# A change to a kernel

A Trainium2 kernel in raw Bass for eight cores. Each change is traced through the code before it is run; then its result is given, and at the end why.

## The inputs

From the reference program:

~~~python
D_MODEL = 1024
BATCH = 8
SEQ = 8192
DEPTH = 1
MIX_WIDTH = D_MODEL
POOL_WIDTH = MIX_WIDTH // 2
POOL_WINDOWS = (2, 4, 8, 16)
N_POOL_GROUPS = len(POOL_WINDOWS)
POOL_GROUP = POOL_WIDTH // N_POOL_GROUPS
HGRN_WIDTH = MIX_WIDTH - POOL_WIDTH
HGRN_HEAD_DIM = 128
HGRN_HEADS = HGRN_WIDTH // HGRN_HEAD_DIM
CHUNK = 64
D_FF = 2816
EPS = 1e-6
IN_COLS = POOL_WIDTH + 5 * HGRN_WIDTH
kernel_name = "hybrid_pool_hgrn2_macaron_encoder"
def setup_inputs(seed: int = 0) -> dict:
    key = jax.random.key(seed)
    ks = jax.random.split(key, 20)
    f32 = jnp.float32
    def nrm(k, shape, fan_in):
        return jax.random.normal(k, shape, f32) * (fan_in ** -0.5)
    def gain(k, shape):
        return 1.0 + 0.02 * jax.random.normal(k, shape, f32)
    return {
        "x": jax.random.normal(ks[0], (BATCH, SEQ, D_MODEL), f32),
        "norm_ffn1": gain(ks[1], (DEPTH, D_MODEL)),
        "w_ffn1_gate": nrm(ks[2], (DEPTH, D_MODEL, D_FF), D_MODEL),
        "w_ffn1_up": nrm(ks[3], (DEPTH, D_MODEL, D_FF), D_MODEL),
        "w_ffn1_down": nrm(ks[4], (DEPTH, D_FF, D_MODEL), D_FF),
        "norm_mix": gain(ks[5], (DEPTH, D_MODEL)),
        "w_in": nrm(ks[6], (DEPTH, D_MODEL, IN_COLS), D_MODEL),
        "pool_w": nrm(ks[7], (DEPTH, N_POOL_GROUPS, POOL_GROUP, POOL_GROUP), POOL_GROUP),
        "pool_scale": gain(ks[8], (DEPTH, POOL_WIDTH)),
        "hgrn_lb": 0.1 * jax.random.normal(ks[9], (2, DEPTH + 1, HGRN_WIDTH), f32),
        "hgrn_gnorm": gain(ks[10], (DEPTH, HGRN_HEAD_DIM)),
        "w_out": nrm(ks[11], (DEPTH, MIX_WIDTH, D_MODEL), MIX_WIDTH),
        "norm_ffn2": gain(ks[12], (DEPTH, D_MODEL)),
        "w_ffn2_gate": nrm(ks[13], (DEPTH, D_MODEL, D_FF), D_MODEL),
        "w_ffn2_up": nrm(ks[14], (DEPTH, D_MODEL, D_FF), D_MODEL),
        "w_ffn2_down": nrm(ks[15], (DEPTH, D_FF, D_MODEL), D_FF),
        "norm_final": gain(ks[16], (D_MODEL,)),
    }
~~~

## The kernel

This version passes the check below. Parts that the changes do not touch are left out, as marked.

~~~python
import numpy as np
from contextlib import ExitStack
import concourse.bass as bass
import concourse.mybir as mybir
from concourse.bass_utils import run_bass_kernel_spmd
F32 = mybir.dt.float32
BF16 = mybir.dt.bfloat16
AF = mybir.ActivationFunctionType
ALU = mybir.AluOpType
D = 1024
DFF = 2816
NF = DFF // 128
NK = D // 128
SEQ = 8192
NCORES = 8
# ... lines 16 to 31 stand in the diff
        deps = []
        for k in r:
            x = self.lw.get(k)
            if x is not None:
                deps.append(x)
        for k in w:
            x = self.lw.get(k)
            if x is not None:
# ... lines 40 to 73 stand in the diff
            key = ("dma", op.dma) if op.dma is not None else ("eng", op.eng)
            need = {}
            for d_ in op.deps:
                if d_.val > need.get(d_.semkey, 0):
                    need[d_.semkey] = d_.val
            ws = []
            wd = waited.setdefault(op.eng, {})
            for sk, v in need.items():
                if wd.get(sk, 0) >= v:
                    continue
                wd[sk] = v
                ws.append((sk, v))
            op.waits = ws
            if op.needs_inc:
                cnt[key] = cnt.get(key, 0) + (16 if op.dma is not None else 1)
                op.semkey = key
                op.val = cnt[key]
        return list(cnt.keys())
    def emit(self, nc, es):
        keys = self.finalize()
# ... lines 94 to 100 left out
        def run(eng_name):
            def body(e):
                for op in per.get(eng_name, []):
                    for sk, v in op.waits:
                        e.wait_ge(sems[sk], v)
                    if op.fn is None:
                        continue
                    ins = op.fn(e)
                    if op.needs_inc:
                        ins.then_inc(sems[op.semkey], 16 if op.dma is not None else 1)
            return body
        block.sync(run("sp"))
        block.scalar(run("act"))
# ... lines 114 to 119 stand in the diff
    rc = np.zeros((3, 4, 128), np.float32)
    for g, w in enumerate(POOL_WINDOWS):
        full = np.zeros((Sv, Sv), np.float32)
        cnts = np.zeros(Sv, np.float32)
# ... lines 124 to 129 left out
        for var in range(3):
            c = var
            rc[var, g] = 1.0 / cnts[c * 128:(c + 1) * 128]
            for pos in range(3):
                sc = c + pos - 1
                if 0 <= sc < 3:
                    B[var, pos, g] = full[sc * 128:(sc + 1) * 128, c * 128:(c + 1) * 128]
    return B, rc
def _consts():
    ident = np.eye(128, dtype=np.float32)
# ... lines 140 to 144 left out
    scanm[:, 0::128] = 0.0
    B, rc = _pool_tables()
    Bl = np.ascontiguousarray(B.reshape(36, 128, 128).transpose(1, 0, 2)).reshape(128, 36 * 128)
    rcl = np.ascontiguousarray(rc.reshape(1, 12 * 128))
# ... lines 149 to 155 stand in the diff
        self.esz = 4 if dt == F32 else 2
        assert off % 4 == 0
        nb = (nelem * self.esz + 3) // 4 * 4
        assert off + nb <= ARENA_BYTES, ("arena overflow", off, nb)
        a = arena[:, off // 4:(off + nb) // 4]
        if dt != F32:
            a = a.bitcast(BF16)
        self.ap = a[:, 0:nelem]
    def pg(self, e0=0, n=None):
        if n is None:
            n = self.nelem - e0
        b0 = self.off + e0 * self.esz
        b1 = self.off + (e0 + n) * self.esz - 1
        return [("pg", i) for i in range(b0 // PAGE, b1 // PAGE + 1)]
class Carver:
    def __init__(self, arena, start, end=ARENA_BYTES):
        self.arena, self.off, self.end = arena, start, end
    def tile(self, nelem, dt):
        t = T_(self.arena, self.off, nelem, dt)
        nb = nelem * t.esz
# ... lines 176 to 182 stand in the diff
    nc = bass.Bass("TRN2", target_bir_lowering=False)
    def din(name, shape):
        return nc.dram_tensor(name, shape, F32, kind="ExternalInput").ap()
    skind = "ExternalOutput" if debug else "Internal"
    def dscr(name, shape, dt):
        return nc.dram_tensor(name, shape, dt, kind=skind).ap()
    x_d = din("x", [S, D])
    wg_d = [din("wg1", [D, DFF]), din("wg2", [D, DFF])]
    wu_d = [din("wu1", [D, DFF]), din("wu2", [D, DFF])]
    wd_d = [din("wd1", [DFF, D]), din("wd2", [DFF, D])]
    win_d = din("win", [D, 3072])
    wout_d = din("wout", [D, D])
    poolw_d = din("poolw", [4, 128, 128])
    nw_d = din("nw", [4, D])
# ... lines 197 to 199 left out
    ident_d = din("c_ident", [128, 128])
# ... lines 201 to 205 left out
    out_d = nc.dram_tensor("out", [S, D], F32, kind="ExternalOutput").ap()
    H_d = dscr("H", [S, D], F32)
    REC_d = [dscr("REC0", [NCH, 128, 1536], BF16), dscr("REC1", [NCH, 128, 1536], BF16)]
    VV_d = dscr("VV", [NCH, 128, 512], BF16)
# ... lines 210 to 221 stand in the diff
    EPS_AP = EPS_T[:]
    stt = sb("stt", [128, 64], F32)
    lbt = sb("lbt", [128, 16], F32)
# ... lines 225 to 383 stand in the diff
        WINv = WIN.ap.rearrange("p (k c) -> p k c", k=NK)
        srcv = win_d.rearrange("(k p) c -> p k c", p=128)
        for pc in range(6):
            wl = []
            for k in range(NK):
                wl += WIN.pg(k * 3072 + pc * 512, 512)
            P.add("pool", lambda e, pc=pc: e.dma_start(out=WINv[:, :, pc * 512:(pc + 1) * 512], in_=srcv[:, :, pc * 512:(pc + 1) * 512]),
                  w=wl, dma=("WIN", pc))
        nwt = cv.tile(D, F32)
        P.add("sp", lambda e: e.dma_start(out=nwt.ap, in_=nw_d[1:2, :].rearrange("a d -> (a d)").partition_broadcast(128)),
              w=nwt.pg() + [("nwt",)], dma=("nwt", "p2", 0))
# ... lines 395 to 411 left out
        ht = [cv.tile(D, F32) for _ in range(4)]
        xn = [cv.tile(D, BF16) for _ in range(2)]
# ... lines 414 to 416 left out
        qs = [[cv.tile(512, F32) for _ in range(4)] for _ in range(2)]
        RST = [cv.tile(4 * 1536, BF16) for _ in range(2)]
# ... lines 419 to 422 left out
        gtmp = [cv.tile(512, F32) for _ in range(2)]
        junk2 = cv.tile(D, BF16)
        NHT = 4
        def rst_pg(d, c, kk_, n):
            return RST[d].pg(((c * 3 + kk_) * 4 + n) * 128, 128)
        def load_h(b):
            for i in range(4):
# ... lines 430 to 436 stand in the diff
            return cnt[0]
        u = uT[0]
        uv = u.ap.rearrange("p (k t) -> p k t", k=NK)
        def norm_stage(b):
            tiles = [b * 4 + i for i in range(4)]
            for ti in tiles:
                xa, xs, col = ht[ti % NHT], xn[ti % 2], 8 + ti % 4
                sq = stt[:, col:col + 1]
                P.add("act", lambda e, xa=xa, sq=sq: e.activation(out=junk2.ap, in_=xa.ap, func=AF.Square, accum_out=sq),
                      r=xa.pg(), w=junk2.pg() + [("st", col)])
            for ti in tiles:
                col = 8 + ti % 4
                sq, rs = stt[:, col:col + 1], stt[:, 32 + col:33 + col]
# ... lines 450 to 453 left out
        def xn_op(ti):
            xa, xs, col = ht[ti % NHT], xn[ti % 2], 8 + ti % 4
            rs = stt[:, 32 + col:33 + col]
            P.add("dve", lambda e, xa=xa, xs=xs, rs=rs: e.scalar_tensor_tensor(out=xs.ap, in0=xa.ap, scalar=rs, in1=nwt.ap, op0=ALU.mult, op1=ALU.mult),
                  r=xa.pg() + [("st", 32 + col), ("nwt",)], w=xs.pg())
        def unit_T(b, i):
            ti = b * 4 + i
            xs = xn[ti % 2]
            bk = 6 + (ti % 2)
            pv = banks[bk][:].bitcast(BF16).rearrange("p (k t) -> p k t", k=NK)
# ... lines 464 to 466 left out
            wl = []
# ... lines 468 to 473 left out
        def unit_tok(b, c0, kind, i):
            bk = nb_() % 2
# ... lines 476 to 650 left out
    def phase3():
        cv = Carver(arena, OFF_WC)
# ... lines 653 to 674 left out
        NR = 4
# ... lines 676 to 682 left out
        hl = [cv.tile(D, F32) for _ in range(4)]
# ... lines 684 to 688 left out
        def run_dir(d):
            order = list(range(NCH)) if d == 0 else list(range(NCH - 1, -1, -1))
            fwd = (d == 0)
            P.add("pool", lambda e: e.memset(St.ap, 0.0), w=St.pg())
            bA = 0
# ... lines 694 to 697 left out
            def ld_rec(i):
                c = order[i]
                sl = i % NR
                P.add("sp", lambda e, c=c, sl=sl: e.dma_start(out=rec[sl].ap, in_=REC_d[d][c]),
                      r=[("dram", "REC%d" % d, c // 4)], w=rec[sl].pg(), dma=("rec", sl))
                P.add("sp", lambda e, c=c, sl=sl: e.dma_start(out=vv[sl].ap, in_=VV_d[c]),
                      r=[("dram", "VV", c // 4)], w=vv[sl].pg(), dma=("vv", sl))
            def ld_b(i):
                c = order[i]
                s3 = i % 3
                s4 = i % 4
                P.add("sp", lambda e, c=c, s3=s3: e.dma_start(out=obl[s3].ap, in_=OB_d[c]), r=[("dram", "OB", c)], w=obl[s3].pg(), dma=("obl", s3))
                P.add("sp", lambda e, c=c, s4=s4: e.dma_start(out=gl[s4].ap, in_=G_d[c]), r=[("dram", "G", c // 4)], w=gl[s4].pg(), dma=("gl", s4))
                lo, hi = max(c - 1, 0), min(c + 1, NCH - 1)
                zv = zl[s3].ap.rearrange("p (j f) -> p j f", j=3)
                P.add("sp", lambda e, lo=lo, hi=hi, c=c, zv=zv: e.dma_start(
                    out=zv[:, lo - c + 1:hi - c + 2, :], in_=Z_d[lo:hi + 1].rearrange("c p f -> p c f")),
                    r=[("dram", "Z", lo // 4), ("dram", "Z", hi // 4)], w=zl[s3].pg(), dma=("zl", s3))
            def ld_h(i):
# ... lines 717 to 723 stand in the diff
                vvv = vv[sl].ap.rearrange("p (n v) -> p n v", n=4)
                return sl, rv, vvv
            def A1_pe(i):
                sl, rv, vvv = views(i)
                pA = banks[bA][:].rearrange("p (n t) -> p n t", n=4)
                bS = bSs[i % 2]
                pS = banks[bS][:].rearrange("p (n t) -> p n t", n=4)
                for n in range(4):
                    P.add("pe", lambda e, pA=pA, rv=rv, n=n: e.matmul(pA[:, n, :], lhsT=rv[:, 1, n, :], rhs=rv[:, 0, n, :], start=True, stop=True),
                          r=rec[sl].pg(), w=BK(bA))
                for n in range(4):
                    P.add("pe", lambda e, pS=pS, rv=rv, vvv=vvv, n=n: e.matmul(pS[:, n, :], lhsT=rv[:, 2, n, :], rhs=vvv[:, n, :], start=True, stop=True),
                          r=rec[sl].pg() + vv[sl].pg(), w=BK(bS))
# ... lines 737 to 752 left out
            def A2_pso(i):
                c = order[i]
                sl, rv, vvv = views(i)
# ... lines 756 to 794 left out
            def PP1(i):
# ... lines 796 to 807 left out
                pl = pooledT[i % 2]
# ... lines 809 to 811 left out
            def PP2(i):
                pl = pooledT[i % 2]
# ... lines 814 to 832 left out
            def S6(i):
                c = order[i]
                s4 = i % 4
                mt = mixT[i % 3]
                mtv = mt.ap.rearrange("p (k t) -> p k t", k=NK)
                h = hl[s4]
                for half in range(2):
                    bk = 6 + half
                    for k in range(NK):
                        P.add("pe", lambda e, bk=bk, k=k, half=half, mtv=mtv: e.matmul(
                            banks[bk][:, :], lhsT=mtv[:, k, :], rhs=WOv[:, k, half * 512:(half + 1) * 512], start=(k == 0), stop=(k == NK - 1)),
                            r=mt.pg(k * 128, 128) + WO.pg(k * D + half * 512, 512), w=BK(bk))
                    hh = h.ap[:, half * 512:(half + 1) * 512]
# ... lines 846 to 852 stand in the diff
                ld_b(0)
            for k in range(-1, NCH + 4):
                if k >= 0 and ok(k + 3):
# ... lines 856 to 881 left out
                    A2_pso(k)
        if 3 in phases:
            run_dir(1)
# ... lines 885 to 903 stand in the diff
    return nc
def _prep_shared(inp):
    ident, maskf, maskb, scanm, Bl, rcl = _consts()
    f = lambda a: np.ascontiguousarray(np.asarray(a, dtype=np.float32))
    hl = f(inp["hgrn_lb"]).reshape(2, 2, 4, 128).transpose(3, 0, 1, 2).reshape(128, 16)
    psc = f(inp["pool_scale"]).reshape(4, 128).T
    nw = np.stack([f(inp["norm_ffn1"])[0], f(inp["norm_mix"])[0], f(inp["norm_ffn2"])[0], f(inp["norm_final"])], 0)
    return {
# ... lines 912 to 914 left out
        "nw": f(nw), "lbp": f(hl), "psc": f(psc), "gn": f(inp["hgrn_gnorm"]).reshape(1, 128),
        "c_ident": ident, "c_maskf": maskf, "c_maskb": maskb, "c_scanm": scanm, "c_bmat": Bl, "c_rc": rcl,
    }
_NC_CACHE = {}
def kernel(**inputs):
    x = np.asarray(inputs["x"], dtype=np.float32)
    B, S, _ = x.shape
    shared = _prep_shared(inputs)
    if S not in _NC_CACHE:
# ... lines 924 to 930 left out
    res = run_bass_kernel_spmd(nc, in_maps, core_ids=list(range(B)))
    return np.stack([np.asarray(r["out"], dtype=np.float32) for r in res.results], 0)
~~~

## The check

Each version is built for the chip and then run in the instruction-level simulator with its race detector on. The run must end, and the outputs must be finite and agree with the reference within bounds. A version can fail by a data race, a semaphore race, a deadlock, NaN or inf, wrong values, a read of memory that it has not written, or a refusal by the build. The simulator fills memory that was never written with NaN and refuses most reads of bytes that still belong to an earlier tile.

## Change 1, to the kernel above

~~~diff
--- before.py
+++ after.py
@@ -16,16 +16,26 @@
 EPS = 1e-6
 POOL_WINDOWS = (2, 4, 8, 16)
 class _Op:
-    __slots__ = ("eng", "fn", "deps", "dma", "needs_inc", "semkey", "val", "waits")
+    __slots__ = ("eng", "fn", "deps", "order", "dma", "needs_inc", "semkey", "val", "waits", "dur", "key", "kb", "seq", "left", "succ", "ready", "t0")
+LAT = 0.12
+DMA_LAT = 1.9
+DMA_RATE = 270.0
 class Prog:
-    COMPUTE = ("pe", "act", "dve", "pool")
     def __init__(self):
-        self.ops = []
+        self.segs = []
         self.lw = {}
         self.rd = {}
-    def add(self, eng, fn, r=(), w=(), dma=None):
+        self.n = 0
+        self.key = 0.0
+    def segment(self, scheduled):
+        self.segs.append((scheduled, []))
+    def add(self, eng, fn, r=(), w=(), dma=None, dur=0.3, key=None, kb=0):
         op = _Op()
         op.eng, op.fn, op.dma = eng, fn, dma
+        op.dur, op.kb = dur, kb
+        op.key = self.key if key is None else key
+        op.seq = self.n
+        self.n += 1
         op.needs_inc = False
         op.semkey = None
         op.val = 0
@@ -40,34 +50,94 @@
                 deps.append(x)
             rr = self.rd.get(k)
             if rr:
-                for v in rr.values():
-                    if isinstance(v, list):
-                        deps.extend(v)
-                    else:
-                        deps.append(v)
-        for k in r:
-            rr = self.rd.setdefault(k, {})
-            if dma is not None:
-                rr.setdefault("_dma", []).append(op)
-            else:
-                rr[eng] = op
+                deps.extend(rr)
         for k in w:
             self.lw[k] = op
-            self.rd[k] = {}
-        dd = []
+            self.rd[k] = []
+        for k in r:
+            rr = self.rd.setdefault(k, [])
+            if not rr or rr[-1] is not op:
+                rr.append(op)
+        dd, od = [], []
         seen = set()
         for d_ in deps:
             if d_ is op or id(d_) in seen:
                 continue
             seen.add(id(d_))
+            od.append(d_)
             if d_.eng == "pe" and eng == "pe" and d_.dma is None and dma is None:
                 continue
             d_.needs_inc = True
             dd.append(d_)
         op.deps = dd
-        self.ops.append(op)
+        op.order = od
+        self.segs[-1][1].append(op)
         return op
+    def schedule(self, ops):
+        inside = set(id(o) for o in ops)
+        for o in ops:
+            o.succ = []
+            o.ready = 0.0
+        heaps = {}
+        free = {}
+        for o in ops:
+            n = 0
+            for d_ in o.order:
+                if id(d_) in inside:
+                    d_.succ.append(o)
+                    n += 1
+            o.left = n
+            if o.eng not in heaps:
+                heaps[o.eng] = ([], [])
+                free[o.eng] = 0.0
+            if n == 0:
+                heapq_push(heaps[o.eng][0], (0.0, o.seq, o))
+        engs = sorted(heaps.keys())
+        dma_free = 0.0
+        out = []
+        while True:
+            best, be = None, None
+            for e in engs:
+                pend, av = heaps[e]
+                if av:
+                    t = free[e]
+                elif pend:
+                    t = max(free[e], pend[0][0])
+                else:
+                    continue
+                if best is None or t < best:
+                    best, be = t, e
+            if be is None:
+                break
+            pend, av = heaps[be]
+            while pend and pend[0][0] <= best + 1e-9:
+                _, _, o = heapq_pop(pend)
+                heapq_push(av, (o.key, o.seq, o))
+            _, _, o = heapq_pop(av)
+            o.t0 = best
+            if o.dma is not None:
+                free[be] = best + o.dur
+                st = max(dma_free, best)
+                dma_free = st + o.kb / DMA_RATE * 1.024
+                fin = dma_free + DMA_LAT
+            else:
+                free[be] = best + o.dur
+                fin = best + o.dur
+            out.append(o)
+            for s in o.succ:
+                lat = 0.0 if (s.eng == o.eng and o.dma is None) else LAT
+                s.ready = max(s.ready, fin + lat)
+                s.left -= 1
+                if s.left == 0:
+                    heapq_push(heaps[s.eng][0], (s.ready, s.seq, s))
+        assert len(out) == len(ops), (len(out), len(ops))
+        self.span = max(free.values())
+        return out
     def finalize(self):
+        ops = []
+        for scheduled, seg in self.segs:
+            ops.extend(self.schedule(seg) if scheduled else seg)
+        self.ops = ops
         cnt = {}
         waited = {}
         for op in self.ops:
@@ -114,6 +184,34 @@
         block.vector(run("dve"))
         block.gpsimd(run("pool"))
         block.tensor(run("pe"))
+def heapq_push(h, x):
+    i = len(h)
+    h.append(x)
+    while i > 0:
+        p = (i - 1) >> 1
+        if h[p][:2] <= x[:2]:
+            break
+        h[i] = h[p]
+        i = p
+    h[i] = x
+def heapq_pop(h):
+    top = h[0]
+    x = h.pop()
+    n = len(h)
+    if n:
+        i = 0
+        while True:
+            c = 2 * i + 1
+            if c >= n:
+                break
+            if c + 1 < n and h[c + 1][:2] < h[c][:2]:
+                c += 1
+            if x[:2] <= h[c][:2]:
+                break
+            h[i] = h[c]
+            i = c
+        h[i] = x
+    return top
 def _pool_tables():
     Sv = 384
     B = np.zeros((3, 3, 4, 128, 128), np.float32)
@@ -149,7 +247,7 @@
     return ident, maskf, maskb, scanm, Bl, rcl
 PAGE = 256
 ARENA_BYTES = 204 * 1024
-OFF_WA, OFF_WB, OFF_WC, OFF_WORK = 0, 44 * 1024, 88 * 1024, 132 * 1024
+OFF_WC = 88 * 1024
 class T_:
     def __init__(self, arena, off, nelem, dt):
         self.off, self.nelem, self.dt = off, nelem, dt
@@ -176,7 +274,7 @@
         self.off += (nb + PAGE - 1) // PAGE * PAGE
         assert self.off <= self.end, ("carver overflow", self.off, self.end)
         return t
-def build(S, debug=False, phases=(1, 2, 3, 4, 5), ffn_nt=2):
+def build(S, debug=False, phases=(1, 2, 3, 4, 5)):
     assert S % 512 == 0
     NCH = S // 128
     NB2 = S // 512
@@ -210,12 +308,15 @@
     G_d = dscr("G", [NCH, 128, 512], F32)
     Z_d = dscr("Z", [NCH, 128, 512], BF16)
     OB_d = dscr("OB", [NCH, 128, 512], F32)
+    WGU_d = [nc.dram_tensor("WGU%d" % i, [11, 7, 128, 1024], BF16, kind="Internal").ap() for i in range(2)]
+    WDN_d = [nc.dram_tensor("WDN%d" % i, [4, 7, 128, 1408], BF16, kind="Internal").ap() for i in range(2)]
     P = Prog()
     es = ExitStack()
     def sb(name, shape, dt):
         return es.enter_context(nc.sbuf_tensor(name, shape, dt))
     arena = sb("arena", [128, ARENA_BYTES // 4], F32)
     ident = sb("ident", [128, 128], BF16)
+    identf = sb("identf", [128, 128], F32)
     expT = sb("expT", [128, 2 * 4 * NCH], F32)
     expTv = expT[:].rearrange("p (d n c) -> p d n c", d=2, n=4)
     EPS_T = sb("eps_t", [128, 8], F32)
@@ -225,159 +326,329 @@
     lbs = sb("lbs", [128, 32], F32)
     psct = sb("psct", [128, 4], F32)
     banks = [es.enter_context(nc.psum_tensor("bank%d" % i, [128, 512], F32)) for i in range(8)]
-    WA = T_(arena, OFF_WA, NK * DFF, BF16)
-    WB = T_(arena, OFF_WB, NK * DFF, BF16)
-    WC = T_(arena, OFF_WC, NF * D, BF16)
-    WAv = WA.ap.rearrange("p (k f) -> p k f", k=NK)
-    WBv = WB.ap.rearrange("p (k f) -> p k f", k=NK)
-    WCv = WC.ap.rearrange("p (f d) -> p f d", f=NF)
+    P.segment(False)
     P.add("pool", lambda e: e.memset(EPS_AP[:, 0:1], EPS), w=[("epsap",)])
     P.add("pool", lambda e: e.memset(EPS_AP[:, 1:8], -0.5), w=[("epsap",)])
     P.add("pool", lambda e: e.dma_start(out=ident[:], in_=ident_d), w=[("ident",)], dma="ident")
+    P.add("sp", lambda e: e.dma_start(out=identf[:], in_=ident_d), w=[("identf",)], dma="identf")
     def BK(i):
         return [("bank", i)]
-    def load_ffn_w(li, which):
-        if "g" in which:
-            for pc in range(4):
-                for (T, dstv, src, nm) in ((WA, WAv, wg_d[li], "WA"), (WB, WBv, wu_d[li], "WB")):
-                    srcv = src.rearrange("(k p) f -> p k f", p=128)
-                    c0, c1 = pc * 704, (pc + 1) * 704
-                    wl = []
-                    for k in range(NK):
-                        wl += T.pg(k * DFF + c0, 704)
-                    P.add("pool", lambda e, dstv=dstv, srcv=srcv, c0=c0, c1=c1: e.dma_start(out=dstv[:, :, c0:c1], in_=srcv[:, :, c0:c1]),
-                          w=wl, dma=(nm, pc))
-        if "d" in which:
-            srcv = wd_d[li].rearrange("(f p) d -> p f d", p=128)
-            for pc in range(2):
-                f0, f1 = pc * 11, (pc + 1) * 11
-                P.add("pool", lambda e, srcv=srcv, f0=f0, f1=f1: e.dma_start(out=WCv[:, f0:f1, :], in_=srcv[:, f0:f1, :]),
-                      w=WC.pg(f0 * D, 11 * D), dma=("WC", pc))
-    def rms_ops(tagp, col, x_ap, x_pg, junk_ap, junk_pg, out_ap, out_pg, nwrow, n=D):
-        sq = stt[:, col:col + 1]
-        rs = stt[:, 32 + col:33 + col]
-        k1, k2 = ("st", col), ("st", 32 + col)
-        P.add("act", lambda e: e.activation(out=junk_ap, in_=x_ap, func=AF.Square, accum_out=sq), r=x_pg, w=junk_pg + [k1])
-        P.add("pool", lambda e: e.tensor_scalar(out=rs, in0=sq, scalar1=1.0 / n, scalar2=EPS, op0=ALU.mult, op1=ALU.add),
-              r=[k1], w=[k2])
-        P.add("pool", lambda e: e.tensor_tensor(out=rs, in0=rs, in1=EPS_AP[:, 1:2], op=ALU.pow), r=[k2, ("epsap",)], w=[k2])
-        P.add("dve", lambda e: e.scalar_tensor_tensor(out=out_ap, in0=x_ap, scalar=rs, in1=nwrow, op0=ALU.mult, op1=ALU.mult),
-              r=x_pg + [k2, ("nwt",)], w=out_pg)
-    def ffn_phase(tagp, src_d, src_nm, dst_d, dst_nm, nw_i, final_i, stcol):
-        cv = Carver(arena, OFF_WORK)
-        nwt = cv.tile(2 * D, F32)
-        nwv = nwt.ap.rearrange("p (a d) -> p a d", a=2)
-        P.add("sp", lambda e: e.dma_start(out=nwv[:, 0, :], in_=nw_d[nw_i:nw_i + 1, :].rearrange("a d -> (a d)").partition_broadcast(128)),
-              w=nwt.pg(0, D) + [("nwt",)], dma=("nwt", tagp, 0))
+    def DK(nm, ti):
+        return [("dram", nm, ti, c) for c in range(8)]
+    def ffn_phase(li, src_d, src_nm, dst_d, dst_nm, nw_i, final_i, stcol):
+        tag = "f%d" % li
+        TB = 1024
+        NBK = S // TB
+        cv = Carver(arena, 0)
+        HB = [[cv.tile(11 * 512, BF16) for _ in range(2)] for _ in range(2)]
+        HT1, HT2, HT4 = [cv.tile(11 * 512, BF16) for _ in range(3)]
+        XB = cv.tile(4 * 2048, BF16)
+        XBv = XB.ap.rearrange("p (i j k t) -> p i j k t", i=2, j=2, k=4)
+        XT = [cv.tile(2048, BF16) for _ in range(3)]
+        NSLOT = 10
+        RING = [cv.tile(1408, BF16) for _ in range(NSLOT)]
+        ER = [cv.tile(512, F32) for _ in range(6)]
+        CR = [cv.tile(512, F32) for _ in range(4)]
+        SG = [cv.tile(512, BF16) for _ in range(4)]
+        RES = [cv.tile(2048, F32) for _ in range(2)]
+        XIN = [cv.tile(D, F32) for _ in range(2)]
+        XS = [cv.tile(D, BF16) for _ in range(2)]
+        NWT = cv.tile(D, F32)
+        STG = [RES[1], cv.tile(2048, F32)]
+        cnt = {"slot": 0, "e": 0, "c": 0, "sg": 0, "stg": 0, "tb": 0, "xin": 0, "xs": 0, "alt": 0, "st": 0}
+        def nxt(nm, n):
+            v = cnt[nm] % n
+            cnt[nm] += 1
+            return v
+        def xq(i, j):
+            return XB.pg((i * 2 + j) * 2048, 2048)
+        P.key = -100.0
+        P.add("sp", lambda e: e.dma_start(out=NWT.ap, in_=nw_d[nw_i:nw_i + 1, :].rearrange("a d -> (a d)").partition_broadcast(128)),
+              w=NWT.pg() + [("nwt",)], dma=("nwt", tag), kb=512)
         if final_i is not None:
-            P.add("sp", lambda e: e.dma_start(out=nwv[:, 1, :], in_=nw_d[final_i:final_i + 1, :].rearrange("a d -> (a d)").partition_broadcast(128)),
-                  w=nwt.pg(D, D) + [("nwt",)], dma=("nwt", tagp, 1))
-        NX = 3 * ffn_nt
-        xt = [cv.tile(D, F32) for _ in range(NX)]
-        xn = [cv.tile(D, BF16) for _ in range(2)]
-        xnT = [cv.tile(NK * 128 * ffn_nt, BF16) for _ in range(2)]
-        hT = cv.tile(NF * 128 * ffn_nt, BF16)
-        sg = [cv.tile(128 * ffn_nt, BF16) for _ in range(2)]
-        TW = 128 * ffn_nt
-        blocks = []
-        t0 = 0
-        ntiles = S // 128
-        while t0 < ntiles:
-            n = min(ffn_nt, ntiles - t0)
-            blocks.append((t0, n))
-            t0 += n
-        gtile = [0]
-        def do_load(b):
-            tb, n = blocks[b]
-            for i in range(n):
-                ti = tb + i
-                xa = xt[ti % NX]
-                P.add("sp", lambda e, xa=xa, ti=ti: e.dma_start(out=xa.ap, in_=src_d[ti * 128:(ti + 1) * 128, :]),
-                      r=[("dram", src_nm, ti)], w=xa.pg(), dma=("xt", tagp, ti % NX))
-        def do_norm(b):
-            tb, n = blocks[b]
-            for i in range(n):
-                ti = tb + i
-                xa = xt[ti % NX]
-                xs = xn[ti % 2]
-                rms_ops(tagp, stcol + ti % 4, xa.ap, xa.pg(), xs.ap, xs.pg(), xs.ap, xs.pg(), nwv[:, 0, :])
-        def do_transpose(b):
-            tb, n = blocks[b]
-            xT = xnT[b % 2]
-            xTv = xT.ap.rearrange("p (k t) -> p k t", k=NK)
-            for i in range(n):
-                ti = tb + i
-                xs = xn[ti % 2]
-                bk = 6 + (ti % 2)
-                pv = banks[bk][:].bitcast(BF16).rearrange("p (k t) -> p k t", k=NK)
-                for k in range(NK):
-                    P.add("pe", lambda e, pv=pv, xs=xs, k=k: e.transpose(out=pv[:, k, :], in_=xs.ap[:, k * 128:(k + 1) * 128], identity=ident[:]),
-                          r=xs.pg(k * 128, 128) + [("ident",)], w=BK(bk))
-                wl = []
-                for k in range(NK):
-                    wl += xT.pg(k * TW + i * 128, 128)
-                P.add("act", lambda e, pv=pv, xTv=xTv, i=i: e.activation(out=xTv[:, :, i * 128:(i + 1) * 128], in_=pv, func=AF.Copy),
-                      r=BK(bk), w=wl)
-        def do_gateup(b, mid_hook):
-            tb, n = blocks[b]
-            ntok = n * 128
-            xT = xnT[b % 2]
-            xTv = xT.ap.rearrange("p (k t) -> p k t", k=NK)
-            hTv = hT.ap.rearrange("p (f t) -> p f t", f=NF)
-            for f in range(NF):
-                if f == NF // 2 and mid_hook is not None:
-                    mid_hook()
-                pg_, pu_ = banks[f % 2], banks[2 + f % 2]
-                for (W, Wv, pp, bki) in ((WA, WAv, pg_, f % 2), (WB, WBv, pu_, 2 + f % 2)):
-                    for k in range(NK):
-                        P.add("pe", lambda e, pp=pp, Wv=Wv, k=k, f=f, xTv=xTv, ntok=ntok: e.matmul(
-                            pp[:, 0:ntok], lhsT=Wv[:, k, f * 128:(f + 1) * 128], rhs=xTv[:, k, 0:ntok], start=(k == 0), stop=(k == NK - 1)),
-                            r=xT.pg(k * TW, ntok) + W.pg(k * DFF + f * 128, 128), w=BK(bki))
-                sgt = sg[f % 2]
-                P.add("act", lambda e, sgt=sgt, pg_=pg_, ntok=ntok: e.activation(out=sgt.ap[:, 0:ntok], in_=pg_[:, 0:ntok], func=AF.Silu),
-                      r=BK(f % 2), w=sgt.pg())
-                P.add("dve", lambda e, sgt=sgt, pu_=pu_, f=f, hTv=hTv, ntok=ntok: e.tensor_tensor(
-                    out=hTv[:, f, 0:ntok], in0=pu_[:, 0:ntok], in1=sgt.ap[:, 0:ntok], op=ALU.mult),
-                    r=sgt.pg() + BK(2 + f % 2), w=hT.pg(f * TW, ntok))
-        def do_down(b):
-            tb, n = blocks[b]
-            hTv = hT.ap.rearrange("p (f t) -> p f t", f=NF)
-            for i in range(n):
-                ti = tb + i
-                xa = xt[ti % NX]
-                for half in range(2):
-                    j = gtile[0]
-                    gtile[0] += 1
-                    bk = 4 + j % 2
-                    pd_ = banks[bk]
-                    for f in range(NF):
-                        P.add("pe", lambda e, pd_=pd_, f=f, i=i, half=half: e.matmul(
-                            pd_[:, :], lhsT=hTv[:, f, i * 128:(i + 1) * 128], rhs=WCv[:, f, half * 512:(half + 1) * 512],
-                            start=(f == 0), stop=(f == NF - 1)),
-                            r=hT.pg(f * TW + i * 128, 128) + WC.pg(f * D + half * 512, 512), w=BK(bk))
-                    xh = xa.ap[:, half * 512:(half + 1) * 512]
-                    P.add("dve", lambda e, pd_=pd_, xh=xh: e.scalar_tensor_tensor(
-                        out=xh, in0=pd_[:, :], scalar=0.5, in1=xh, op0=ALU.mult, op1=ALU.add),
-                        r=BK(bk) + xa.pg(half * 512, 512), w=xa.pg(half * 512, 512))
-                if final_i is not None:
-                    xs = xn[ti % 2]
-                    rms_ops(tagp, stcol + 4 + ti % 4, xa.ap, xa.pg(), xs.ap, xs.pg(), xa.ap, xa.pg(), nwv[:, 1, :])
-                P.add("sp", lambda e, xa=xa, ti=ti: e.dma_start(out=dst_d[ti * 128:(ti + 1) * 128, :], in_=xa.ap),
-                      r=xa.pg(), w=[("dram", dst_nm, ti)], dma=("xt", tagp, ti % NX))
-        nb = len(blocks)
-        do_load(0)
-        if nb > 1:
-            do_load(1)
-        do_norm(0)
-        do_transpose(0)
-        for b in range(nb):
-            if b + 2 < nb:
-                do_load(b + 2)
-            hook = (lambda b=b: do_norm(b + 1)) if b + 1 < nb else None
-            do_gateup(b, hook)
-            if b + 1 < nb:
-                do_transpose(b + 1)
-            do_down(b)
+            NWF = cv.tile(D, F32)
+            P.add("sp", lambda e: e.dma_start(out=NWF.ap, in_=nw_d[final_i:final_i + 1, :].rearrange("a d -> (a d)").partition_broadcast(128)),
+                  w=NWF.pg(), dma=("nwf", tag), kb=512)
+        def copy_f(eng, out_ap, out_pg, in_ap, in_pg, dur, key):
+            if eng == "act":
+                P.add("act", lambda e: e.activation(out=out_ap, in_=in_ap, func=AF.Copy), r=in_pg, w=out_pg, dur=dur, key=key)
+            else:
+                P.add(eng, lambda e: e.tensor_copy(out=out_ap, in_=in_ap), r=in_pg, w=out_pg, dur=dur, key=key)
+        def tt(eng, out_ap, out_pg, a_ap, a_pg, b_ap, b_pg, op, dur, key):
+            P.add(eng, lambda e: e.tensor_tensor(out=out_ap, in0=a_ap, in1=b_ap, op=op), r=a_pg + b_pg, w=out_pg, dur=dur, key=key)
+        def chain(bk, lhs, lhs_pg, rhs, rhs_pg, start, key):
+            def f(e):
+                ins = None
+                n = len(lhs)
+                for k in range(n):
+                    ins = e.matmul(banks[bk][:, :], lhsT=lhs[k], rhs=rhs[k], start=(start and k == 0), stop=(k == n - 1), skip_group_check=True)
+                return ins
+            P.add("pe", f, r=lhs_pg + rhs_pg, w=BK(bk), dur=len(lhs) * 0.2158, key=key)
+        def norm_tile(b, tt_, key):
+            ti = b * 8 + tt_
+            xi = XIN[nxt("xin", 2)]
+            xs = XS[nxt("xs", 2)]
+            col = stcol + nxt("st", 4)
+            sq, rs = stt[:, col:col + 1], stt[:, 32 + col:33 + col]
+            P.add("sp", lambda e: e.dma_start(out=xi.ap, in_=src_d[ti * 128:(ti + 1) * 128, :]),
+                  r=DK(src_nm, ti), w=xi.pg(), dma=("xin", tag, XIN.index(xi)), kb=512, dur=0.1, key=key - 8)
+            P.add("act", lambda e: e.activation(out=xs.ap, in_=xi.ap, func=AF.Square, accum_out=sq), r=xi.pg(), w=xs.pg() + [("st", col)], dur=1.1, key=key)
+            P.add("pool", lambda e: e.tensor_scalar(out=rs, in0=sq, scalar1=1.0 / D, scalar2=EPS, op0=ALU.mult, op1=ALU.add),
+                  r=[("st", col)], w=[("st", 32 + col)], dur=0.2, key=key)
+            P.add("pool", lambda e: e.tensor_tensor(out=rs, in0=rs, in1=EPS_AP[:, 1:2], op=ALU.pow),
+                  r=[("st", 32 + col), ("epsap",)], w=[("st", 32 + col)], dur=0.85, key=key)
+            P.add("dve", lambda e: e.scalar_tensor_tensor(out=xs.ap, in0=xi.ap, scalar=rs, in1=NWT.ap, op0=ALU.mult, op1=ALU.mult),
+                  r=xi.pg() + [("st", 32 + col), ("nwt",)], w=xs.pg(), dur=1.29, key=key)
+            bk = 6 + nxt("tb", 2)
+            pv = banks[bk][:].bitcast(BF16).rearrange("p (k t) -> p k t", k=8)
+            def ftr(e):
+                ins = None
+                for k in range(8):
+                    ins = e.transpose(out=pv[:, k, :], in_=xs.ap[:, k * 128:(k + 1) * 128], identity=ident[:])
+                return ins
+            P.add("pe", ftr, r=xs.pg() + [("ident",)], w=BK(bk), dur=0.6, key=key)
+            j, q = tt_ // 4, tt_ % 4
+            outv = XBv[:, :, j, :, q * 128:(q + 1) * 128]
+            wl = []
+            for i in range(2):
+                for k in range(4):
+                    wl += XB.pg((i * 2 + j) * 2048 + k * 512 + q * 128, 128)
+            copy_f("act" if nxt("alt", 2) == 0 else "dve", outv, wl, pv.rearrange("p (i k) t -> p i k t", i=2), BK(bk), 1.06, key)
+        def norm_adds(key):
+            q = lambda i, j: XBv[:, i, j].rearrange("p k t -> p (k t)")
+            T1, T2, T4 = [t.ap for t in XT]
+            p1, p2, p4 = [t.pg() for t in XT]
+            tt("dve", T1, p1, q(0, 1), xq(0, 1), q(0, 0), xq(0, 0), ALU.subtract, 1.25, key)
+            tt("dve", T2, p2, q(1, 1), xq(1, 1), T1, p1, ALU.subtract, 1.25, key)
+            tt("dve", T4, p4, q(1, 0), xq(1, 0), T2, p2, ALU.subtract, 1.25, key)
+            tt("dve", q(0, 1), xq(0, 1), q(1, 1), xq(1, 1), q(0, 1), xq(0, 1), ALU.subtract, 1.25, key)
+        def prep(dram, f1, f2, k1, k2, kk, sl, off, key):
+            n = kk * 128
+            si = nxt("stg", 2)
+            st = STG[si]
+            v = st.ap.rearrange("p (q n) -> p q n", q=4)
+            srcv = dram.rearrange("(k p) f -> p k f", p=128)
+            for qi, (f, k) in enumerate(((f1, k1), (f1, k2), (f2, k1), (f2, k2))):
+                P.add("sp", lambda e, qi=qi, f=f, k=k: e.dma_start(
+                    out=v[:, qi, 0:n].rearrange("p (k c) -> p k c", k=kk), in_=srcv[:, k:k + kk, f * 128:(f + 1) * 128]),
+                    w=st.pg(qi * 512, n), dma=("stg", tag, si, qi), kb=kk * 64, dur=0.1, key=key - 20)
+            A11, A12, A21, A22 = [(v[:, qi, 0:n], st.pg(qi * 512, n)) for qi in range(4)]
+            o = [(RING[x].ap[:, off:off + n], RING[x].pg(off, n)) for x in sl]
+            d1, d2 = 0.17 + n / 960.0, 0.2 + n / 420.0
+            da = 0.2 + n / 1200.0
+            dc = 0.12 + n / 1900.0
+            copy_f("act", o[0][0], o[0][1], A11[0], A11[1], da, key)
+            copy_f("act", o[1][0], o[1][1], A12[0], A12[1], da, key)
+            copy_f("act", o[6][0], o[6][1], A22[0], A22[1], da, key)
+            tt("pool", o[5][0], o[5][1], A11[0], A11[1], A21[0], A21[1], ALU.subtract, d2, key)
+            tt("dve", A21[0], A21[1], A21[0], A21[1], A22[0], A22[1], ALU.add, d1, key)
+            copy_f("dve", o[2][0], o[2][1], A21[0], A21[1], dc, key)
+            tt("dve", A21[0], A21[1], A21[0], A21[1], A11[0], A11[1], ALU.subtract, d1, key)
+            copy_f("act", o[3][0], o[3][1], A21[0], A21[1], da, key)
+            tt("pool", o[4][0], o[4][1], A12[0], A12[1], A21[0], A21[1], ALU.subtract, d2, key)
+        def ring_save(b, sl, dram, dk, key, n):
+            if NBK > 1:
+                for pi in range(7):
+                    s_ = RING[sl[pi]]
+                    P.add("sp", lambda e, s_=s_, pi=pi: e.dma_start(out=dram[pi], in_=s_.ap[:, 0:n]),
+                          r=s_.pg(0, n), w=[("wd",) + dk + (pi,)], dma=("ring", sl[pi]), kb=n // 4, dur=0.1, key=key + pi)
+        def ring_fetch(b, sl, dram, dk, key, n):
+            for pi in range(7):
+                s_ = RING[sl[pi]]
+                P.add("sp", lambda e, s_=s_, pi=pi: e.dma_start(out=s_.ap[:, 0:n], in_=dram[pi]),
+                      r=[("wd",) + dk + (pi,)], w=s_.pg(0, n), dma=("ring", sl[pi]), kb=n // 4, dur=0.1, key=key - 22 + pi)
+        def gateup_group(b, i, key):
+            dk = ("gu", li, i)
+            dram = WGU_d[li][i]
+            sl = [nxt("slot", NSLOT) for _ in range(7)]
+            if b == 0:
+                for (W, off) in ((wg_d[li], 0), (wu_d[li], 512)):
+                    prep(W, i, 11 + i, 0, 4, 4, sl, off, key - 14)
+                ring_save(b, sl, dram, dk, key, 1024)
+            else:
+                ring_fetch(b, sl, dram, dk, key, 1024)
+            r_ = (b * 11 + i) % 3
+            xrhs = [
+                (XBv[:, 0, 0], xq(0, 0)), (XBv[:, 1, 0], xq(1, 0)), (XT[0].ap.rearrange("p (k t) -> p k t", k=4), XT[0].pg()),
+                (XT[1].ap.rearrange("p (k t) -> p k t", k=4), XT[1].pg()), (XBv[:, 1, 1], xq(1, 1)), (XBv[:, 0, 1], xq(0, 1)),
+                (XT[2].ap.rearrange("p (k t) -> p k t", k=4), XT[2].pg()),
+            ]
+            step = 8 * 0.2158
+            ban = [(r_, (r_ + 1) % 3, (r_ + 2) % 3), (3 + r_, 3 + (r_ + 1) % 3, 3 + (r_ + 2) % 3)]
+            k0 = key
+            def mm(m, pi, bk, start, pos):
+                s_ = RING[sl[pi]]
+                lhs = [s_.ap[:, m * 512 + k * 128:m * 512 + (k + 1) * 128] for k in range(4)]
+                x, xp = xrhs[pi]
+                chain(bk, lhs, s_.pg(m * 512, 512), [x[:, k, :] for k in range(4)], xp, start, k0 + pos * step + m * 0.86)
+            def ecopy(bk, pos):
+                t = ER[nxt("e", 6)]
+                copy_f("act", t.ap, t.pg(), banks[bk][:, :], BK(bk), 0.6, k0 + pos * step)
+                return t
+            sgs = {}
+            def fin(m, bk, et, ci, cj, pos):
+                ky = k0 + pos * step
+                if et is not None:
+                    c = CR[nxt("c", 4)]
+                    tt("dve", c.ap, c.pg(), banks[bk][:, :], BK(bk), et.ap, et.pg(), ALU.add, 0.69, ky)
+                    s_ap, s_pg = c.ap, c.pg()
+                else:
+                    s_ap, s_pg = banks[bk][:, :], BK(bk)
+                if m == 0:
+                    g = SG[nxt("sg", 4)]
+                    sgs[(ci, cj)] = g
+                    P.add("act", lambda e: e.activation(out=g.ap, in_=s_ap, func=AF.Silu), r=s_pg, w=g.pg(), dur=0.6, key=ky)
+                else:
+                    g = sgs[(ci, cj)]
+                    hb = HB[ci][cj]
+                    eng = "dve" if et is None else "pool"
+                    tt(eng, hb.ap[:, i * 512:(i + 1) * 512], hb.pg(i * 512, 512), s_ap, s_pg, g.ap, g.pg(), ALU.mult, 0.69 if eng == "dve" else 1.3, ky)
+            e1, e2, e5 = {}, {}, {}
+            for m in range(2):
+                mm(m, 0, ban[m][0], True, 0)
+                e1[m] = ecopy(ban[m][0], 0)
+            for m in range(2):
+                mm(m, 1, ban[m][1], True, 1)
+                fin(m, ban[m][1], e1[m], 0, 0, 1)
+            for m in range(2):
+                mm(m, 2, ban[m][2], True, 2)
+                e5[m] = ecopy(ban[m][2], 2)
+            for m in range(2):
+                mm(m, 3, ban[m][0], False, 3)
+                e2[m] = ecopy(ban[m][0], 3)
+            for m in range(2):
+                mm(m, 4, ban[m][2], False, 4)
+                fin(m, ban[m][2], e2[m], 0, 1, 4)
+            for m in range(2):
+                mm(m, 5, ban[m][0], False, 5)
+                fin(m, ban[m][0], e5[m], 1, 1, 5)
+            for m in range(2):
+                mm(m, 6, ban[m][0], False, 6)
+                fin(m, ban[m][0], None, 1, 0, 6)
+            ky = k0 + 7 * step
+            s0 = slice(i * 512, (i + 1) * 512)
+            hv = lambda t: (t.ap[:, s0], t.pg(i * 512, 512))
+            B11, B12, B21, B22 = hv(HB[0][0]), hv(HB[0][1]), hv(HB[1][0]), hv(HB[1][1])
+            T1, T2, T4 = hv(HT1), hv(HT2), hv(HT4)
+            tt("dve", T1[0], T1[1], B12[0], B12[1], B11[0], B11[1], ALU.subtract, 0.43, ky)
+            tt("dve", T2[0], T2[1], B22[0], B22[1], T1[0], T1[1], ALU.subtract, 0.43, ky)
+            tt("dve", T4[0], T4[1], B21[0], B21[1], T2[0], T2[1], ALU.subtract, 0.43, ky)
+            tt("dve", B12[0], B12[1], B22[0], B22[1], B12[0], B12[1], ALU.subtract, 0.43, ky)
+        def down_group(b, g, key):
+            dk = ("dn", li, g)
+            dram = WDN_d[li][g]
+            sl = [nxt("slot", NSLOT) for _ in range(7)]
+            if b == 0:
+                for (k, kk) in ((0, 4), (4, 4), (8, 3)):
+                    prep(wd_d[li], g, 4 + g, k, 11 + k, kk, sl, k * 128, key - 14)
+                ring_save(b, sl, dram, dk, key, 1408)
+            else:
+                ring_fetch(b, sl, dram, dk, key, 1408)
+            res = RES[0] if b == 0 else RES[g % 2]
+            resv = res.ap.rearrange("p (t h c) -> p t h c", t=8, h=2)
+            rpg = []
+            for dh in range(2):
+                pl = []
+                for t in range(8):
+                    pl += res.pg((t * 2 + dh) * 128, 128)
+                rpg.append(pl)
+            for dh in range(2):
+                c0 = (dh * 4 + g) * 128
+                P.add("sp", lambda e, dh=dh, c0=c0: e.dma_start(
+                    out=resv[:, :, dh, :], in_=src_d[b * 1024:(b + 1) * 1024, c0:c0 + 128].rearrange("(t p) c -> p t c", p=128)),
+                    r=[("dram", src_nm, b * 8 + t, dh * 4 + g) for t in range(8)], w=rpg[dh], dma=("res", tag, RES.index(res), dh), kb=512, dur=0.1, key=key - 10)
+            xrhs = [HB[0][0], HB[1][0], HT1, HT2, HB[1][1], HB[0][1], HT4]
+            step = 11 * 0.2158
+            k0 = key
+            r_ = g % 3
+            s3 = 0 if g % 2 == 0 else 3
+            bA, bB, bC = s3 + r_, s3 + (r_ + 1) % 3, s3 + (r_ + 2) % 3
+            def mm(pi, bk, start, pos):
+                s_ = RING[sl[pi]]
+                x = xrhs[pi]
+                chain(bk, [s_.ap[:, k * 128:(k + 1) * 128] for k in range(11)], s_.pg(0, 1408),
+                      [x.ap[:, k * 512:(k + 1) * 512] for k in range(11)], x.pg(), start, k0 + pos * step)
+            def ecopy(bk, pos):
+                t = ER[nxt("e", 6)]
+                copy_f("act", t.ap, t.pg(), banks[bk][:, :], BK(bk), 0.6, k0 + pos * step)
+                return t
+            def fin(bk, et, ci, cj, pos):
+                ky = k0 + pos * step
+                c = CR[nxt("c", 4)]
+                if et is not None:
+                    tt("dve", c.ap, c.pg(), banks[bk][:, :], BK(bk), et.ap, et.pg(), ALU.add, 0.69, ky)
+                else:
+                    copy_f("act", c.ap, c.pg(), banks[bk][:, :], BK(bk), 0.6, ky)
+                tb = 6 + nxt("tb", 2)
+                def ftr(e):
+                    ins = None
+                    for t in range(4):
+                        ins = e.transpose(out=banks[tb][:, t * 128:(t + 1) * 128], in_=c.ap[:, t * 128:(t + 1) * 128], identity=identf[:])
+                    return ins
+                P.add("pe", ftr, r=c.pg() + [("identf",)], w=BK(tb), dur=0.5, key=ky)
+                rv = resv[:, 4 * cj:4 * cj + 4, ci, :]
+                rp = []
+                for t in range(4 * cj, 4 * cj + 4):
+                    rp += res.pg((t * 2 + ci) * 128, 128)
+                P.add("dve", lambda e: e.scalar_tensor_tensor(
+                    out=rv, in0=banks[tb][:, :].rearrange("p (t c) -> p t c", t=4), scalar=0.5, in1=rv, op0=ALU.mult, op1=ALU.add),
+                    r=BK(tb) + rp, w=rp, dur=0.72, key=ky)
+            mm(0, bA, True, 0)
+            e1 = ecopy(bA, 0)
+            mm(1, bB, True, 1)
+            fin(bB, e1, 0, 0, 1)
+            mm(2, bC, True, 2)
+            e5 = ecopy(bC, 2)
+            mm(3, bA, False, 3)
+            e2 = ecopy(bA, 3)
+            mm(4, bC, False, 4)
+            fin(bC, e2, 0, 1, 4)
+            mm(5, bA, False, 5)
+            fin(bA, e5, 1, 1, 5)
+            mm(6, bA, False, 6)
+            fin(bA, None, 1, 0, 6)
+            o_d = H_d
+            for dh in range(2):
+                c0 = (dh * 4 + g) * 128
+                P.add("sp", lambda e, dh=dh, c0=c0: e.dma_start(
+                    out=o_d[b * 1024:(b + 1) * 1024, c0:c0 + 128].rearrange("(t p) c -> p t c", p=128), in_=resv[:, :, dh, :]),
+                    r=rpg[dh], w=[("dram", "H", b * 8 + t, dh * 4 + g) for t in range(8)],
+                    dma=("res", tag, RES.index(res), dh), kb=512, dur=0.1, key=k0 + 8 * step)
+        def final_tile(ti, key):
+            xi = XIN[nxt("xin", 2)]
+            xs = XS[nxt("xs", 2)]
+            col = stcol + 4 + nxt("st", 4)
+            sq, rs = stt[:, col:col + 1], stt[:, 32 + col:33 + col]
+            P.add("sp", lambda e: e.dma_start(out=xi.ap, in_=H_d[ti * 128:(ti + 1) * 128, :]),
+                  r=DK("H", ti), w=xi.pg(), dma=("xin", tag, XIN.index(xi)), kb=512, dur=0.1, key=key - 5)
+            P.add("act", lambda e: e.activation(out=xs.ap, in_=xi.ap, func=AF.Square, accum_out=sq), r=xi.pg(), w=xs.pg() + [("st", col)], dur=1.1, key=key)
+            P.add("pool", lambda e: e.tensor_scalar(out=rs, in0=sq, scalar1=1.0 / D, scalar2=EPS, op0=ALU.mult, op1=ALU.add),
+                  r=[("st", col)], w=[("st", 32 + col)], dur=0.2, key=key)
+            P.add("pool", lambda e: e.tensor_tensor(out=rs, in0=rs, in1=EPS_AP[:, 1:2], op=ALU.pow),
+                  r=[("st", 32 + col), ("epsap",)], w=[("st", 32 + col)], dur=0.85, key=key)
+            P.add("dve", lambda e: e.scalar_tensor_tensor(out=xi.ap, in0=xi.ap, scalar=rs, in1=NWF.ap, op0=ALU.mult, op1=ALU.mult),
+                  r=xi.pg() + [("st", 32 + col)] + NWF.pg(), w=xi.pg(), dur=1.29, key=key)
+            P.add("sp", lambda e: e.dma_start(out=out_d[ti * 128:(ti + 1) * 128, :], in_=xi.ap),
+                  r=xi.pg(), w=[("dram", "out", ti, 0)], dma=("xin", tag, XIN.index(xi)), kb=512, dur=0.1, key=key)
+        GU, DN = 11 * 12.1, 4 * 16.6
+        for t_ in range(8):
+            norm_tile(0, t_, t_ * 0.1 - 30)
+        norm_adds(-20)
+        for b in range(NBK):
+            base = b * (GU + DN)
+            for i in range(11):
+                gateup_group(b, i, base + i * 12.1)
+                if final_i is not None and b > 0 and 1 <= i <= 8:
+                    final_tile((b - 1) * 8 + i - 1, base + i * 12.1)
+            if b + 1 < NBK:
+                for t_ in range(8):
+                    norm_tile(b + 1, t_, base + GU + t_ * 5)
+                norm_adds(base + GU + 45)
+            for g in range(4):
+                down_group(b, g, base + GU + g * 16.6)
+        if final_i is not None:
+            for t_ in range(8):
+                final_tile((NBK - 1) * 8 + t_, NBK * (GU + DN))
     def phase2():
         cv = Carver(arena, 0)
         WIN = cv.tile(NK * 3072, BF16)
@@ -430,7 +701,7 @@
                 ti = b * 4 + i
                 xa = ht[ti % NHT]
                 P.add("sp", lambda e, xa=xa, ti=ti: e.dma_start(out=xa.ap, in_=H_d[ti * 128:(ti + 1) * 128, :]),
-                      r=[("dram", "H", ti)], w=xa.pg(), dma=("ht", ti % NHT))
+                      r=DK("H", ti), w=xa.pg(), dma=("ht", ti % NHT))
         cnt = [0]
         def nb_():
             cnt[0] += 1
@@ -717,7 +988,7 @@
                 c = order[i]
                 s4 = i % 4
                 P.add("sp", lambda e, c=c, s4=s4: e.dma_start(out=hl[s4].ap, in_=H_d[c * 128:(c + 1) * 128, :]),
-                      r=[("dram", "H", c)], w=hl[s4].pg(), dma=("hl", s4))
+                      r=DK("H", c), w=hl[s4].pg(), dma=("hl", s4))
             def views(i):
                 sl = i % NR
                 rv = rec[sl].ap.rearrange("p (k n t) -> p k n t", k=3, n=4)
@@ -846,7 +1117,7 @@
                     P.add("dve", lambda e, bk=bk, hh=hh: e.tensor_tensor(out=hh, in0=banks[bk][:, :], in1=hh, op=ALU.add),
                           r=BK(bk) + h.pg(half * 512, 512), w=h.pg(half * 512, 512))
                 P.add("sp", lambda e, h=h, c=c: e.dma_start(out=H_d[c * 128:(c + 1) * 128, :], in_=h.ap),
-                      r=h.pg(), w=[("dram", "H", c)], dma=("hl", s4))
+                      r=h.pg(), w=DK("H", c), dma=("hl", s4))
             for i in range(min(3, NCH)):
                 ld_rec(i)
             if fwd:
@@ -885,19 +1156,17 @@
         if 4 in phases:
             run_dir(0)
     if 1 in phases:
-        load_ffn_w(0, "gd")
-        ffn_phase("p1", x_d, "x", H_d, "H", 0, None, 0)
+        P.segment(True)
+        ffn_phase(0, x_d, "x", H_d, "H", 0, None, 0)
+    P.segment(False)
     if 2 in phases:
         phase2()
     if 3 in phases or 4 in phases:
-        if 5 in phases:
-            load_ffn_w(1, "g")
         phase3()
     if 5 in phases:
-        if not (3 in phases or 4 in phases):
-            load_ffn_w(1, "g")
-        load_ffn_w(1, "d")
-        ffn_phase("p4", H_d, "H", out_d, "out", 2, 3, 24)
+        P.segment(True)
+        ffn_phase(1, H_d, "H", out_d, "out", 2, 3, 16)
+    P.segment(False)
     P.add("sp", None, r=[k for k in P.lw.keys() if k[0] == "dram"])
     P.emit(nc, es)
     es.close()
~~~

### Trace

1. Hunks in order.
- `_Op`: scheduling fields, cost constants; `Prog` holds segments.
- `add`: `rd` becomes a list of all readers; new `order` list; `schedule` reorders a segment; `finalize` walks the new order.
- Heap helpers.
- `OFF_WA/WB/WORK` removed; `ffn_nt` removed.
- DRAM scratch `WGU_d`, `WDN_d`; SBUF `identf` fp32.
- `ffn_phase` rewritten as a seven-product scheme: tiles HB, HT, XB, XT, RING (10 slots), ER, CR, SG, RES, XIN, XS, STG; banks 0-5 for products, 6-7 for transposes; semaphores "ring", "stg", "res", "xin", "nwt", "nwf".
- Phases 2 and 3: H keys become `DK("H", ti)`, eight column keys.
- Main: FFN phases scheduled, second call with `stcol=16`.

2. Scheduler. An op enters a heap only when `s.left == 0`, so `out` is topological over `order`, PE-to-PE edges included. `finalize` assigns `val` in that order and each engine emits in that order, so every wait names an earlier op: no cycle. Do two DMAs on one semaphore fly together? "ring" slot: prep writes, save reads, the next fetch writes the same pages and waits on the save. "res": load, DVE update, store and next load all share `rpg[dh]`. "xin": load, store, load share `xi.pg()`. "stg" per quarter `qi`: successive loads share the first pages. Each is chained by a page dependency. A skipped wait (`wd.get(sk, 0) >= v`) rests on a higher count of the same compute engine, whose queue is in order, or on such a chained DMA.

3. Space, in bytes per partition. HB 4×11264=45056; HT 33792; XB 16384; XT 12288; RING 10×2816=28160; ER 12288; CR 8192; SG 4096; RES 16384; XIN 8192; XS 4096; NWT 4096; STG[1] 8192. Sum 201216; with NWF 205312, below `ARENA_BYTES` 208896. Every tile is a multiple of 256. Outside the arena: ident 256, identf 512, expT 8×64×4=2048, EPS 32, stt 256, lbt 64, lbs 128, psct 16: total 212208. The Trainium skill, "SBUF — State Buffer", gives 224 KiB less a 16 KiB scratch, about 208 KiB. About 600 bytes remain; it fits.

4. `stt` columns. Second phase: norm 16..19, final 20..23, `rs` at 48..55, inside 64. Phase 2 uses 8..11. `accum_out=sq` writes `("st", col)` before the pool ops read it.

5. `norm_tile` shapes. `pv` is 1024 bf16 per partition, one bank. `outv = XBv[:, :, j, :, q*128:...]` is [p, 2, 4, 128] and matches `pv.rearrange("p (i k) t -> p i k t", i=2)`. Page list `wl` starts at `(i*2+j)*2048 + k*512 + q*128`, 256 bytes each, exact. All eight tiles fill XB before `norm_adds`. For block b+1 the writes follow the gateup chains of b through the reader lists.

6. Algebra. A11=(f1,k1), A12=(f1,k2), A21=(f2,k1), A22=(f2,k2). `prep` yields o0=A11, o1=A12, o2=S1=A21+A22, o3=S2=S1−A11, o4=S4=A12−S2, o5=S3=A11−A21, o6=A22. Right sides: B11, B21, T1=B12−B11, T2=B22−T1, B22, T3=B22−B12 (in place, after T1), and `T4` = B21−T2. Products: bank a=P1, copied to e1; bank b=P2, C11=P1+P2. Bank c=S1T1, copied to e5. Bank a += S2T2 gives U2, copied to e2. Bank c += S4·B22; C12=U2+S1T1+S4B22. Bank a += S3T3 gives U3; C22=U3+e5. Bank a += A22(B21−T2); C21=U3−A22(T2−B21). This is the Winograd form, signs correct. Both gate (m=0) and up (m=1) follow it, and `HB[ci][cj]` column block `i` maps to f=i or 11+i, matching `11 + k` in the down `prep`.

7. PSUM accumulation. `mm(..., False, ...)` adds onto a bank whose first chain had `start=True` over all 128×512 elements. Is any bit cleared between? Only banks 6-7 take transposes. The Trainium skill, "PSUM — Partial Sum Buffer", states that `last_mm` leaves the bits set and that a synchronised read mid-group is allowed. `ecopy` reads `BK(bk)` and the next chain writes `BK(bk)`, so it waits. Each bank has one reader per stage: no ACT/DVE pair. The fp32 transpose writes fp32 with `identf`, loaded by sync without cast. Pool `tt` in `fin` runs only when `et` is set, with CR and SG in SBUF.

8. Rings of scratch. ER allocations per group: e1 0,1; e5 2,3; e2 4,5. e5 is read at position 5, the next group rewrites later. SG: each `g` is consumed at m=1 of the same position. Down: three ER of six. RING: seven slots per group mod 10; group 0 uses 0..6, group 1 uses 7,8,9,0..3, written after group 0's chains in program order. The down `prep` covers offsets 0, 512, 1024 with n=512, 512, 384: 1408, the whole slot. Gateup save reads 0..1023, both halves written.

9. STG aliasing. `STG[0]` is `RES[1]`; for b=0 `res = RES[0]`, and later uses of RES[1] are ordered by pages. With kk=3 only 384 of 512 are written and read.

10. DRAM. `WGU_d[li][i][pi]` is written at b=0 under `("wd",)+dk+(pi,)` and read under the same key. The residual load of `src_d` for columns (dh·4+g) precedes the store to H through `rpg`; in phase 5 the norm load of tile `ti` reads all eight keys and the store waits on it. Block b+1's norm touches other rows. `final_tile` for b=1, i=1..8 gives tiles 0..7; b=7 gives 48..55; the tail gives 56..63. Phases 2 and 3 use `DK` in the three printed places.

11. `("nwt",)` key. The DVE op reads `NWT.ap` with `r=... [("nwt",)]`, not its pages. NWT lies at bytes 188928..193023. Phase 2 carves from 0: WIN 49152, nwt, then tiles partly left out. A phase 2 write over NWT's pages waits only on the NWT load. Phase 2's first tile with `("nwt",)` in `w` waits on all readers, but others do not. The last NWT reader is block 7's norm, whose results feed the stores of H rows 7168 onward only; phase 2's engines, however, run their streams after all phase 1 ops in queue order. An SP load sits behind the final H store, which waited on DVE counts past that reader. ACT and Pool end phase 1 having waited on PE or DVE results downstream of it, and DVE writes carry waits on those. The phase 5 NWT load lists `("nwt",)` and its pages in `w`. The carve of phase 2 at that offset is left out.

12. Precision. Sums S1..S4, T1..T4 are rounded to bf16, and h-level sums likewise; the error grows by a small factor over the plain product, halved by `scalar=0.5` against the residual. The bound is not printed.

13. Weighing. No race, cycle, overflow or unwritten read follows from the printed lines. The riskiest new access is the continued accumulation into bank a after `ecopy`, closed by `w=BK(bk)` in `chain` and `start=(start and k == 0)`. Remaining risks are the added bf16 error and the narrow SBUF margin. The forecast is a pass.

Verdict before the run: it passes the check (chance of passing: 66 in 100).

### Result

The version passed the check. It also gave the right result on a Trainium2 chip.

## Why change 1 passed

A near version failed with a data race:

~~~text
PsumBankConflict: PSUM bank conflict (core 0): DVE READ(bank6) and the earlier Activation READ(bank6) both use PSUM bank 6, partitions 0-31, and nothing orders them: the earlier instruction is Activation instruction #5 and engine DVE is only synchronized with Activation instructions through #2.
Prior Instruction I-8968 : ACT Activation out=[dt.bfloat16@arena_set+39424:[[104448, 128], [512, 4], [1, 128]]] in=[dt.bfloat16@bank6_set:[[1024, 128], [1, 512]], 0, 1, 0] func=ActivationFunctionType.Copy  update:S[s16]++1
[cut]
~~~

From that version to this one:

~~~diff
--- before.py
+++ after.py
@@ -409,11 +409,10 @@
             P.add("pe", ftr, r=xs.pg() + [("ident",)], w=BK(bk), dur=0.6, key=key)
             j, q = tt_ // 4, tt_ % 4
+            outv = XBv[:, :, j, :, q * 128:(q + 1) * 128]
+            wl = []
             for i in range(2):
-                outv = XBv[:, i, j, :, q * 128:(q + 1) * 128]
-                wl = []
                 for k in range(4):
                     wl += XB.pg((i * 2 + j) * 2048 + k * 512 + q * 128, 128)
-                inv = pv[:, i * 4:(i + 1) * 4, :]
-                copy_f("act" if nxt("alt", 2) == 0 else "dve", outv, wl, inv, BK(bk), 0.62, key)
+            copy_f("act" if nxt("alt", 2) == 0 else "dve", outv, wl, pv.rearrange("p (i k) t -> p i k t", i=2), BK(bk), 1.06, key)
         def norm_adds(key):
             q = lambda i, j: XBv[:, i, j].rearrange("p k t -> p (k t)")
~~~

The fragile place is the evacuation of the transpose bank in `norm_tile`. `Prog.add` orders a read only after the last writer, `self.lw.get(k)`; two readers of one key get no edge. The Trainium skill, "PSUM — Partial Sum Buffer", states that two engines on one bank × quadrant at once collide, reads against reads and disjoint columns included.

The near version issued `copy_f` inside `for i in range(2)`, with `nxt("alt", 2)` sending half 0 to ACT and half 1 to DVE, both with `BK(bk)` as a read only. The message fits: a DVE read and an earlier Activation read of bank6 that nothing orders, the ACT Copy I-8968 taking 512 bf16 into a 4×128 output. The DVE instruction is cut off; it is likely the `i = 1` half. Message and skill page agree.

This version has one `copy_f(..., pv.rearrange("p (i k) t -> p i k t", i=2), BK(bk), 1.06, key)` over all 1024 elements, so each fill has one reader. The next `ftr` has `w=BK(bk)` and waits on it through `deps.extend(rr)`; the next reader waits on that write. In `gateup_group` and `down_group`, every `ecopy` or `fin` read of a bank is likewise separated from the next by a PE write to `BK(bk)`.

The trace in hindsight. Step 7 decided it: "Each bank has one reader per stage: no ACT/DVE pair". Step 5 checked the single copy's shapes, pages and write order but not its readers of the bank, and step 13 ranked continued accumulation above it.

Step 11 rested on the left-out carve of phase 2. Step 3's totals 201216, 205312 and 212208 recount correctly. Step 12 guessed at an unprinted bound.

The pass settles the SBUF fit, the bf16 error of the seven-product scheme and, for the detector, the `("nwt",)` ordering. The chip run gave the right result as well.

To carry over. Where a dependency tracker orders only against writers, list every reader of a PSUM bank between two PE writes and check that they sit on one engine or are chained. Splitting one bank's evacuation by columns between ACT and DVE, with nothing that orders the two reads, puts two unordered engines on one bank × quadrant.
